# A change to a kernel

A Trainium2 kernel in Tile for eight cores. Each change is traced through the code before it is run; then its result is given, and at the end why.

## The inputs

From the reference program:

~~~python
D_MODEL = 2048
BATCH = 1
SEQ = 256
DEPTH = 1
CTX_LEN = 256
GRID_W = 64
Q_BLOCK = 128
ROPE_THETA = 10000.0
EPS = 1e-6
ADA_CHUNKS = 6
A_HEADS = 16
A_KV_HEADS = 4
A_HEAD_DIM = 128
B_HEADS = 8
B_HEAD_DIM = 64
B_V_DIM = 2 * B_HEAD_DIM
A_Q = A_HEADS * A_HEAD_DIM
A_KV = A_KV_HEADS * A_HEAD_DIM
B_QK = B_HEADS * 2 * B_HEAD_DIM
B_V = B_HEADS * B_V_DIM
KV_WIDTH = 2 * A_KV + B_QK + B_V
IN_WIDTH = KV_WIDTH + A_Q + B_QK + 2 * D_MODEL
D_FF = -(-8 * D_MODEL // (3 * 256)) * 256
kernel_name = "hybrid_gqa_diffattn_prefix_dit_block"
_drawn_inputs = setup_float32
def setup_float32(seed: int = 0) -> dict:
    key = jax.random.key(0)
    ks = jax.random.split(key, 24)
    f32 = jnp.float32
    L = DEPTH
    def w(k, shape, fan_in, s=1.0):
        return jax.random.normal(k, shape, f32) * (s * fan_in ** -0.5)
    def gain(k, shape):
        return 1.0 + 0.05 * jax.random.normal(k, shape, f32)
    return {
        'x': jax.random.normal(ks[0], (BATCH, SEQ, D_MODEL), f32),
        'c': jax.random.normal(ks[1], (BATCH, D_MODEL), f32),
        'ctx': jax.random.normal(ks[2], (BATCH, CTX_LEN, D_MODEL), f32),
        'c_ctx': jax.random.normal(ks[3], (D_MODEL,), f32),
        'w_ada': w(ks[4], (L, D_MODEL, ADA_CHUNKS * D_MODEL), D_MODEL, 0.5),
        'b_ada': 0.02 * jax.random.normal(ks[5], (L, ADA_CHUNKS * D_MODEL), f32),
        'norm1_g': gain(ks[6], (L, D_MODEL)),
        'w_in': w(ks[7], (L, D_MODEL, IN_WIDTH), D_MODEL),
        'q_norm_a': gain(ks[8], (L, A_HEAD_DIM)),
        'k_norm_a': gain(ks[9], (L, A_HEAD_DIM)),
        'q_norm_b': gain(ks[10], (L, B_HEAD_DIM)),
        'k_norm_b': gain(ks[11], (L, B_HEAD_DIM)),
        'lam_q1': 0.1 * jax.random.normal(ks[12], (L, B_HEAD_DIM), f32),
        'lam_k1': 0.1 * jax.random.normal(ks[13], (L, B_HEAD_DIM), f32),
        'lam_q2': 0.1 * jax.random.normal(ks[14], (L, B_HEAD_DIM), f32),
        'lam_k2': 0.1 * jax.random.normal(ks[15], (L, B_HEAD_DIM), f32),
        'subln_g': gain(ks[16], (L, B_V_DIM)),
        'w_br_a': w(ks[17], (L, A_Q, D_MODEL), A_Q),
        'w_br_b': w(ks[18], (L, B_V, D_MODEL), B_V),
        'w_out': w(ks[19], (L, D_MODEL, D_MODEL), D_MODEL),
        'norm2_g': gain(ks[20], (L, D_MODEL)),
        'w_ff_gate': w(ks[21], (L, D_MODEL, D_FF), D_MODEL),
        'w_ff_up': w(ks[22], (L, D_MODEL, D_FF), D_MODEL),
        'w_ff_down': w(ks[23], (L, D_FF, D_MODEL), D_FF),
    }
def setup_float32(seed=0):
    import zlib
    import numpy as np
    out = dict(_drawn_inputs(seed))
    spreads = {}
    factors = {'norm1_g': 8.0,
     'q_norm_a': 8.0,
     'k_norm_a': 8.0,
     'q_norm_b': 8.0,
     'k_norm_b': 8.0,
     'lam_q1': 8.0,
     'lam_k1': 4.166,
     'lam_q2': 64.0,
     'lam_k2': 8.0,
     'subln_g': 7.505,
     'norm2_g': 3.681}
    for name, (base, spread) in spreads.items():
        noise = np.random.default_rng([zlib.crc32(name.encode()), seed]).standard_normal(out[name].shape)
        drawn = base * np.exp(spread * noise) if base else spread * noise
        out[name] = __import__('jax').numpy.asarray(drawn.astype(out[name].dtype))
    for name, factor in factors.items():
        out[name] = (out[name] * factor).astype(out[name].dtype)
    return out
def setup_inputs():
    return {k: jnp.asarray(v).astype(jnp.bfloat16) for k, v in setup_float32(0).items()}
~~~

## The kernel

This version passes the check below. Parts that the changes do not touch are left out, as marked.

~~~python
import math
import numpy as np
import ml_dtypes
import concourse.bass as bass
from concourse import mybir
BF = mybir.dt.bfloat16
F32 = mybir.dt.float32
F16 = mybir.dt.float16
AF = mybir.ActivationFunctionType
ALU = mybir.AluOpType
AX = mybir.AxisListType
C8 = ("core_a", "core_b", "hbm")
EPS = 1e-6
# ... lines 14 to 25 left out
def _rope_tables():
    def ang(hd):
        nf = hd // 4
        freqs = (10000.0 ** (-np.arange(nf, dtype=np.float32) / nf)).astype(np.float32)
        row = np.repeat(np.arange(4, dtype=np.float32), 64)
# ... lines 31 to 37 stand in the diff
    V, A, P, T, S = nc.vector, nc.scalar, nc.gpsimd, nc.tensor, nc.sync
    SYNC = mybir.DependencyInfo(mybir.DependencyClass.Sync, mybir.DependencyReason.DATA)
    NOSYNC = mybir.DependencyInfo(mybir.DependencyClass.NoSync, mybir.DependencyReason.DATA)
    hist = []
    def wd(dst, src):
        d = S.dma_start(out=dst, in_=src)
        if len(hist) >= 8:
            tc.add_manual_dep(d.ins, hist[-LIMIT].ins.name, SYNC, reason="bound the loads in flight")
# ... lines 46 to 52 stand in the diff
    with tc.sbuf_pool(name="cst", bufs=1) as cst, \
         tc.sbuf_pool(name="ring", bufs=12) as ring, \
# ... lines 55 to 57 left out
        def bank(name="pb"):
            return psp.tile([128, 512], F32, tag="b", name=name)
        def bankp(name="pp"):
            return ppp.tile([128, 512], F32, tag="p", name=name)
        def bankb(name="pbb"):
            return psp.tile([128, 1024], BF, tag="b", name=name)
        def bankbp(name="ppb"):
            return ppp.tile([128, 1024], BF, tag="p", name=name)
        def bankh(name="pbh"):
            return psp.tile([128, 1024], F16, tag="b", name=name)
        def slot():
            return ring.tile([128, 4224], BF, tag="w", name="w")
        g1 = cst.tile([128, 8, 2, 2, 2], F32, name="g1")
        gg = cst.tile([128, 8, 2], F32, name="gg")
        bufA = cst.tile([128, 4144], BF, name="bufA")
        bufO = cst.tile([128, 8, 256], BF, name="bufO")
        bufB = cst.tile([128, 2, 8, 256], BF, name="bufB")
        hbuf = cst.tile([128, 8192], BF, name="hbuf")
        hT = hbuf[:, 0:4096].bitcast(F16).rearrange("p (k n) -> p k n", k=16)
        hcT = hbuf[:, 4096:8192].bitcast(F16).rearrange("p (k n) -> p k n", k=16)
        cg = bufA[:, 0:4096].bitcast(F16).rearrange("p (r k n) -> p r k n", r=8, k=16)
        xg = bufB[:].rearrange("p j r n -> p (j r n)").bitcast(F16).rearrange("p (r k n) -> p r k n", r=8, k=16)
        with tc.collective(replica_groups=GROUPS, shared_outs=[g1[:], gg[:], bufA[:], bufB[:], bufO[:]], sems=16) as cc:
            sem = list(cc.sems)
            def send(dst, src, pat="R p f -> S p R f", form="repeat", s=None):
                s = sem.pop(0) if s is None else s
                inc = cc.remote_dma_broadcast_einops(dst, src, remote_sem=s, **{form: pat})
                return lambda **k: cc.wait_inc(s, inc, acquire=[dst], **k)
            def bcast(*a, block=False, **k):
                send(*a, **k)(block_collective=block)
# ... lines 88 to 95 left out
            xst = sq2[:].rearrange("p j n -> p (j n)").bitcast(F16).rearrange("p (i k n) -> p i k n", i=2, k=16)
            scr = cst.tile([128, 2, 384], F32, name="scr")
            act = scr[:].rearrange("p t n -> p (t n)").bitcast(BF).rearrange("p (k n) -> p k n", k=6)
            TA = cst.tile([128, 2, 2, 2, 128], F32, name="TA")
            wl = TA[:].rearrange("p a b c d -> p (a b c d)").bitcast(BF).rearrange("p (k g c) -> p k g c", k=16, g=2)
            ident = cst.tile([128, 128], BF, name="ident")
            identh = cst.tile([128, 128], F16, name="identh")
# ... lines 103 to 109 stand in the diff
            onesb = cst.tile([1, 128], BF, name="onesb")
            svT = cst.tile([128, 62], F32, name="svT")
# ... lines 112 to 116 left out
            xo = cst.tile([128, 2, 256], BF, name="xo")
            def warm(n, bk=bankp):
                pw_ = bk("warm")
                for _ in range(n):
                    T.matmul(pw_[:], identh[:], xst[:].rearrange("p i k n -> p (i k n)")[:, 0:512], start=True, stop=True)
# ... lines 122 to 147 left out
            def coff(base, kind):
                if kind == "q":
                    return pid * 256 + base
                if kind == "h":
                    return (pid >> 1) * 128 + base
                return pid * 128 + base
# ... lines 154 to 166 left out
            with tc.manual_schedule(engines={EN.PE, EN.DVE, EN.Activation, EN.Pool, EN.SP}):
# ... lines 168 to 172 left out
                A.dma_start(out=sv[16:32, :], in_=ins["c_ctx"][:].rearrange("(k p) -> k p", p=128))
                A.dma_start(out=ident[:], in_=ident_d[:])
# ... lines 175 to 184 stand in the diff
                A.activation(th[:], svT[:, 0:32], AF.Tanh, scale=0.5)
                ssq = cst.tile([128, 2], F32, name="ssq")
# ... lines 187 to 200 left out
                for i in range(2):
# ... lines 202 to 205 left out
                    if i == 0:
                        s0 = sem.pop(0)
                        inc0 = cc.remote_dma_broadcast_einops(xg.rearrange("p r k n -> p r (k n)"), xst[:, 0, :, :].rearrange("p k n -> p (k n)"),
                                                              remote_sem=s0, repeat="R p f -> S p R f")
# ... lines 210 to 214 left out
                for ch in range(2):
                    ada_mv(wa[ch], ch, [m1[:, ch, j, :] for j in range(2)])
# ... lines 217 to 231 stand in the diff
                def modulate(hdst, src, cond):
                    for k in range(16):
                        r, j = k // 2, k % 2
                        sca, shi = A1[:, r, j, cond:cond + 1], g1[:, r, 0, j, cond:cond + 1]
                        dst, s_ = hdst[:, k, :].rearrange("p (r n) -> p r n", r=8), src[:, :, k, :]
                        if k % 3 != 2:
                            V.tensor_scalar(out=dst, in0=s_, scalar1=sca, scalar2=shi, op0=ALU.mult, op1=ALU.add)
# ... lines 239 to 247 stand in the diff
            S.dma_start(out=own[:], in_=own_d[:].rearrange("a p r -> p a r")[:, bass.ds(pid, 1), :].rearrange("p a r -> p (a r)"))
            wd(xo[:], ins["x"][0].rearrange("(t p) c -> p t c", p=128)[:, :, bass.ds(pid * 256, 256)])
            def wload(src, nk, step):
                w = slot()[:, 0:256 * nk].rearrange("p (k c) -> p k c", k=nk)
# ... lines 252 to 259 stand in the diff
            qk = cst.tile([128, 2, 5, 128], F16, name="qk")
            kc = cst.tile([128, 2, 2, 128], F16, name="kc")
            vv = cst.tile([128, 4, 2, 128], BF, name="vv")
            kT = cst.tile([128, 2, 512], F16, name="kT")
            qT = cst.tile([128, 4, 256], F16, name="qT")
            P.memset(qT[:, 2:4, :], 0.0)
            oT = cst.tile([128, 3, 256], BF, name="oT")
            def f_tile(n, name):
                return tmp.tile([128, 384], F32, tag="f", bufs=7, name=name)[:, 0:n]
            def sums(parts, n, width, mid=None):
                sj = tmp.tile([128, 384], F32, tag="sj", bufs=2, name="sj")[:, 0:n * width]
                A.activation(sj, parts, AF.Square, scale=width ** -0.5)
                ms = tmp.tile([128, 4], F32, tag="ms", bufs=4, name="ms")
                V.reduce_sum(ms[:, 0:n], sj.rearrange("p (n w) -> p n w", n=n), axis=AX.X)
                V.tensor_scalar(out=ms[:, 0:n], in0=ms[:, 0:n], scalar1=EPS, scalar2=None, op0=ALU.add)
                rr = tmp.tile([128, 4], F32, tag="rr", bufs=6, name="rr")
# ... lines 276 to 281 left out
            A2 = cst.tile([128, 2], F32, name="A2")
            xso0 = cst.tile([128, 256], BF, name="xso0")
# ... lines 284 to 330 stand in the diff
                V.tensor_scalar(out=gm[:], in0=ad[:, 0, :, 0], scalar1=0.5, scalar2=None, op0=ALU.mult)
                V.scalar_tensor_tensor(out=A2[:], in0=ad[:, 2, :, 0], scalar=1.0, in1=svT[:, 48:50], op0=ALU.add, op1=ALU.mult)
# ... lines 333 to 340 left out
            def fill(us):
                while us > 0:
                    us -= step()
            def fill_to(n):
                while done[0] < n and step() < 9:
                    pass
# ... lines 347 to 352 left out
                def score(self):
                    for qt, inst, rq in self.insts:
                        ps = self.bf("sc")
                        T.matmul(ps[:], qT[:, inst, 128 * qt:128 * qt + 128], kT[:, inst // 2, :], start=True, stop=True)
                        self.ps.append(ps)
# ... lines 358 to 370 left out
                def recip(self, i):
                    rc = tmp.tile([128, 1], F32, tag="rc", bufs=8, name="rc")
                    V.reciprocal(rc[:], self.sm[i][:])
                    self.rc[i] = rc
                def trans(self, i):
                    self.pt[i] = self.bb("pT")
                    for m in range(4):
                        T.transpose(self.pt[i][:, m * 128:m * 128 + 128], self.pr[i][:, 128 * m:128 * m + 128], ident[:])
                def copy(self, i, eng):
                    st = tmp.tile([128, 512], BF, tag="st", bufs=4, name="st")
                    (V.tensor_copy if eng is V else A.copy)(st[:], self.pt[i][:, 0:512])
                    self.st[i] = st
                def out(self, i):
                    self.po[i] = self.bf("po")
                    for m in range(4):
                        T.matmul(self.po[i][:, 0:128], self.st[i][:, m * 128:m * 128 + 128], vv[:, m, self.vidx, :], start=(m == 0), stop=(m == 3))
            def attend(B, f, after):
# ... lines 388 to 411 left out
                B.out(2)
                fill(f[5])
# ... lines 414 to 428 stand in the diff
                    V.tensor_scalar(out=gq[:, o:o + w_], in0=pgv[0][:, o:o + w_], scalar1=s_, scalar2=None, op0=ALU.mult)
                A.activation(sg[:], pgv[0][:, 384:512], AF.Copy, scale=0.8)
                TB = cst.tile([128, 2, 2, 2, 64], F32, name="TB")
                wait_c()
                modulate(hcT, cg, 1)
                def tables(tb, half, base, segs):
                    for rt in range(2):
                        cosv, sinv = rope[:, rt, base:base + half], rope[:, rt, base + half:base + 2 * half]
                        for i, o in segs:
                            g_ = gq[:, o:o + 2 * half]
                            V.tensor_tensor(out=tb[:, rt, 0, i, :].rearrange("p (h d) -> p h d", h=2), in0=cosv.unsqueeze(1).to_broadcast([128, 2, half]),
# ... lines 440 to 446 stand in the diff
                V.tensor_tensor(out=lp[:], in0=lv[:, 0:4:2, :], in1=lv[:, 1:4:2, :], op=ALU.mult)
                ls = cst.tile([128, 2], F32, name="ls")
                V.reduce_sum(ls[:], lp[:], axis=AX.X)
                A.activation(ls[:], ls[:], AF.Exp)
# ... lines 451 to 461 stand in the diff
                ms = cst.tile([128, 16], F32, name="msb")
                rr = cst.tile([128, 16], F32, name="rrb")
# ... lines 464 to 487 left out
                kg = f_tile(256, "kg")
# ... lines 489 to 510 left out
                for rt in range(2):
                    T.transpose(pk[:, rt * 128:rt * 128 + 128], kc[:, rt, 1, :], identh[:])
                V.tensor_copy(kT[:, 1, :], pk[:, 0:512])
# ... lines 514 to 552 stand in the diff
                    nl = tmp.tile([128, 1], F32, tag="nl", name="nl")
                    V.tensor_tensor(out=nl[:], in0=B.rc[2 * g + 1][:], in1=nlam[:], op=ALU.mult)
# ... lines 555 to 558 left out
                    so = tmp.tile([128, 1], F32, tag="so", name="so")
# ... lines 560 to 562 left out
                def diff_r(o1, so):
                    V.tensor_scalar(out=so[:], in0=so[:], scalar1=EPS, scalar2=None, op0=ALU.add)
                    ro = tmp.tile([128, 1], F32, tag="ro", name="ro")
                    P.tensor_tensor(out=ro[:], in0=so[:], in1=mhalf[:, 0:1], op=ALU.pow)
                    return o1, ro
                def diff_out(o1, ro):
                    ob = tmp.tile([128, 128], BF, tag="ob", name="ob")
                    V.scalar_tensor_tensor(out=ob[:], in0=o1[:], scalar=ro[:], in1=sg[:], op0=ALU.mult, op1=ALU.mult)
# ... lines 571 to 679 stand in the diff
                def merge(t):
                    pbb = bankp("pbb")
                    for j in range(2):
                        for r in range(8):
                            T.matmul(pbb[:, 128 * j:128 * j + 128], wbb[:, r, 128 * j:128 * j + 128], bufO[:, r, 128 * t:128 * t + 128], start=(r == 0), stop=(r == 7))
# ... lines 685 to 700 stand in the diff
                def out_proj(t):
                    pw = bankp("pw")
# ... lines 703 to 712 left out
                    if t == 0:
                        bcast(bx[0].rearrange("p r j c -> p r (j c)"), xso0[:])
                        sent5.append(cc.last_trigger)
# ... lines 716 to 726 stand in the diff
            P.tensor_copy(identf[:], ident[:])
            drs = cst.tile([128, 2, 128], F32, name="drs")
# ... lines 729 to 760 left out
            for d in hist[-4:]:
                tc.add_manual_dep(d.ins, sent4[1].ins.name, SYNC, reason="the exchange of the merged rows goes ahead of the loads")
# ... lines 763 to 773 left out
            for d in hist[n0:n0 + 4]:
                tc.add_manual_dep(d.ins, sent5[0].ins.name, SYNC, reason="the exchange of the rows goes ahead of the loads")
# ... lines 776 to 794 left out
            def ff_ev(pg):
                for f, pb in pg.items():
# ... lines 797 to 801 left out
                    for i, b_ in enumerate((pgt, pup)):
                        c_ = V.tensor_copy(bs[0:n, i:i + 1], b_[:, 256:257])
                        tc.add_manual_dep(c_.ins, rBc[0].ins.name, NOSYNC, reason="the row scales come first")
# ... lines 805 to 818 left out
            for i, (k0, n, w) in enumerate(last_cols):
# ... lines 820 to 823 left out
                tc.add_manual_dep(c_.ins, evs[-1].ins.name, NOSYNC, reason="the earlier columns come first")
# ... lines 825 to 869 left out
            def scatter(t, hs):
                s_, inc = sem.pop(0), 0
                for h in hs:
                    inc += cc.remote_dma_broadcast_einops(bi[:, t, h, :, :], pT[:, t, h, :, :], remote_sem=s_, rearrange="R p S f -> S p R f")
                return lambda: cc.wait_inc(s_, inc, acquire=[bi[:, t, h, :, :] for h in hs], block_collective=False)
            def gather(t, hs, wait):
                wait()
                s_, inc = sem.pop(0), 0
                for h in hs:
# ... lines 879 to 882 left out
                    inc += cc.remote_dma_broadcast_einops(bo[:, t, h, :, :], fin[:, t, h, :], remote_sem=s_, repeat="R p f -> S p R f")
                cc.wait_inc(s_, inc, acquire=[bo[:, t, h, :, :] for h in hs], block_collective=False)
# ... lines 885 to 897 left out
~~~

## The check

Each version is built for the chip and then run in the instruction-level simulator with its race detector on. The run must end, and the outputs must be finite and agree with the reference within bounds. A version can fail by a data race, a semaphore race, a deadlock, NaN or inf, wrong values, a read of memory that it has not written, or a refusal by the build. The simulator fills memory that was never written with NaN and refuses most reads of bytes that still belong to an earlier tile. Tile gives a tile its slot at its first write; tiles of one tag take their slots in the order in which the code first writes them, while other ready work may be reordered; a deadlock over slots is found when the kernel is built.

## Change 1, to the kernel above

~~~diff
--- before.py
+++ after.py
@@ -31,7 +31,7 @@
         col = np.tile(np.arange(64, dtype=np.float32), 4)
         return np.concatenate([row[:, None] * freqs, col[:, None] * freqs], axis=-1)
     a, b = ang(128), ang(64)
-    t = np.concatenate([np.cos(a), np.sin(a), np.cos(b), np.sin(b)], axis=-1).astype(np.float32)
+    t = np.concatenate([np.cos(a), np.sin(a), np.cos(b), np.sin(b)], axis=-1).astype(np.float16)
     return np.ascontiguousarray(t.reshape(2, 128, 192).transpose(1, 0, 2))
 def kernel(tc, ins, outs):
     nc = tc.nc
@@ -46,7 +46,6 @@
         hist.append(d)
         return d
     ident_d = nc.inline_tensor(np.eye(128, dtype=np.float32).astype(ml_dtypes.bfloat16), "ident_const")
-    identh_d = nc.inline_tensor(np.eye(128, dtype=np.float16), "identh_const")
     grp_d = nc.inline_tensor(np.kron(np.eye(32, dtype=np.float32), np.ones((4, 4), dtype=np.float32)), "grp_const")
     own_d = nc.inline_tensor(np.repeat(np.eye(8, dtype=np.float32)[:, None, :], 128, axis=1), "own_const")
     rope_d = nc.inline_tensor(_rope_tables(), "rope_const")
@@ -103,7 +102,7 @@
             grp = cst.tile([128, 128], F32, name="grp")
             mhalf = cst.tile([128, 16], F32, name="mhalf")
             ones = cst.tile([128, 128], F32, name="ones")
-            rope = scr[:].rearrange("p t n -> p (t n)")[:, 0:384].rearrange("p (t n) -> p t n", t=2)
+            rope = scr[:].rearrange("p t n -> p (t n)")[:, 0:192].bitcast(F16).rearrange("p (t n) -> p t n", t=2)
             gv = cst.tile([1, 768], BF, name="gv")
             gq = cst.tile([128, 384], F32, name="gq")
             sg = cst.tile([128, 128], F32, name="sg")
@@ -175,10 +174,10 @@
                 A.dma_start(out=xc[:, 1, :], in_=ins["ctx"][0].rearrange("n (q d) -> (n q) d", q=4))
                 A.activation(th[:, 0:1], mhalf[:, 0:1], AF.Tanh)
                 P.dma_start(out=grp[:], in_=grp_d[:])
-                P.dma_start(out=identh[:], in_=identh_d[:])
                 P.dma_start(out=sv[32:48, :], in_=ins["norm1_g"][0].rearrange("(k p) -> k p", p=128))
                 for nm, o, w_ in (('q_norm_a', 0, 128), ('k_norm_a', 128, 128), ('q_norm_b', 256, 64), ('k_norm_b', 320, 64), ('subln_g', 384, 128), ('lam_q1', 512, 64), ('lam_k1', 576, 64)):
                     P.dma_start(out=gv[:, o:o + w_], in_=ins[nm][:, :])
+                V.tensor_copy(identh[:], ident[:])
                 pv = bankb()
                 T.transpose(pv[:, 0:32], sv[0:32, :], ident[0:32, 0:32])
                 V.tensor_copy(svT[:, 0:32], pv[:, 0:32])
@@ -217,15 +216,20 @@
                 inc0 += cc.remote_dma_broadcast_einops(g1[:].rearrange("p r a b c -> p r (a b c)"), m1[:].rearrange("p a b c -> p (a b c)"),
                                                        remote_sem=s0, repeat="R p f -> S p R f")
                 warm(10)
-                dB = load_wi(SEGB, wB, 384, ((0, 8),), 4)
-                load_wi(SEGB, wB, 384, ((8, 4),), 4)
-                S.dma_start(out=rope, in_=rope_d[:])
-                load_wi(SEGB, wB, 384, ((12, 4),), 4)
-                for d in dB[:4]:
+                dA = load_wi(SEGA, wA, 512, ((0, 8), ), 4)
+                wA1 = slot()[:, 0:4096].rearrange("p (k c) -> p k c", k=8)
+                for k in range(8):
+                    wA[8 + k] = wA1[:, k, :]
+                for a in (0, 4):
+                    for o, w_, base, kind in SEGA:
+                        wd(wA1[:, a:a + 4, o:o + w_], win[:, 8 + a:12 + a, bass.ds(coff(base, kind), w_)])
+                    if a == 0:
+                        S.dma_start(out=rope, in_=rope_d[:])
+                for d in dA[:4]:
                     tc.add_manual_dep(d.ins, m1_done[-1].ins.name, SYNC, reason="the first exchanges go ahead of the loads")
                 cc.wait_inc(s0, inc0, acquire=[g1[:], bufB[:]])
                 wait_c = send(cg.rearrange("p r k n -> p r (k n)"), xst[:, 1, :, :].rearrange("p k n -> p (k n)"))
-                tc.add_manual_dep(cc.last_trigger.ins, dB[3].ins.name, SYNC, reason="the first loads go ahead of the exchange of ctx")
+                tc.add_manual_dep(cc.last_trigger.ins, dA[2].ins.name, SYNC, reason="the first loads go ahead of the exchange of ctx")
                 V.scalar_tensor_tensor(out=A1[:], in0=g1[:, :, 1, :, :], scalar=1.0,
                                        in1=n1g.rearrange("p (r j) -> p r j", r=8).unsqueeze(3).to_broadcast([128, 8, 2, 2]),
                                        op0=ALU.add, op1=ALU.mult)
@@ -239,9 +243,9 @@
                         else:
                             A.activation(dst, s_, AF.Identity, bias=shi, scale=sca)
                 modulate(hT, xg, 0)
-            load_wi(SEGA, wA, 512, ((0, 8), (8, 8)), 4)
+            load_wi(SEGB, wB, 384, ((0, 8), (8, 8)), 4)
             wgt = [slot()[:, 0:4096].rearrange("p (k c) -> p k c", k=16) for _ in range(2)]
-            for ab in (1, 0):
+            for ab in (0, 1):
                 for k in range(0, 16, 4):
                     wd(wgt[ab][:, k:k + 4, :], win[:, k:k + 4, bass.ds(pid * 256 + GT[ab], 256)])
             own = cst.tile([128, 8], F32, name="own")
@@ -252,8 +256,8 @@
                 for k in range(0, nk, step):
                     wd(w[:, k:k + step, :], src[0].rearrange("(k p) c -> p k c", p=128)[:, k:k + step, :])
                 return w
+            wba = wload(ins["w_br_a"], 16, 4)
             wbb = wload(ins["w_br_b"], 8, 4)
-            wba = wload(ins["w_br_a"], 16, 4)
             for ch in (2, 3, 4):
                 wa[ch] = load_ada(ch)
             wot = wload(ins["w_out"], 16, 4)
@@ -284,47 +288,58 @@
             xso1 = cst.tile([128, 262], BF, name="xso1")
             xso = [xso0[:].rearrange("p (j c) -> p j c", j=2), xso1[:, 0:258].rearrange("p (j c) -> p j c", j=2)]
             xoT = cst.tile([128, 2, 256], BF, name="xoT")
-            pA, pCA, pbb, mbs = [], [], [], []
+            pB, pCB, mas = [], [], []
+            bA = bufA[:, 0:4096].rearrange("p (t r h n) -> p t r h n", t=2, r=8, h=2)
             def steps():
-                for rt in range(2):
-                    pA.append(bank("pa"))
-                for rt, ks in ((0, range(0, 8)), (1, range(0, 8)), (0, range(8, 16)), (1, range(8, 16))):
-                    for k in ks:
-                        T.matmul(pA[rt][:], hT[:, k, 128 * rt:128 * rt + 128], wA[k][:, 0:512], start=(k == 0), stop=(k == 15))
-                        yield 0.263
-                for kv in range(2):
-                    pb = bankp("pca")
-                    pCA.append(pb)
-                    for rt in range(2):
-                        for k in range(16):
-                            T.matmul(pb[:, 128 * rt:128 * rt + 128], hcT[:, k, 128 * rt:128 * rt + 128],
-                                     wA[k][:, 256 + 128 * kv:384 + 128 * kv], start=(k == 0), stop=(k == 15))
-                            yield 0.066
-                def gate(ab, j, after=None):
-                    pg = bankp("pg")
-                    for k in range(16):
-                        T.matmul(pg[:, 0:256], wgt[ab][:, k, 128 * j:128 * j + 128], hT[:, k, :], start=(k == 0), stop=(k == 15))
-                        if k < 15:
-                            yield 0.131
-                    A.activation(tg[:, ab, j, :], pg[:, 0:256], AF.Tanh, scale=0.5)
-                    yield 0.131
-                for j in range(2):
-                    yield from gate(1, j)
+                for _ in range(2):
+                    pB.append(bankp("pb"))
+                    pCB.append(bankp("pcb"))
+                for k0 in range(0, 16, 4):
+                    for h_, pb, n in ((hT, pB, 384), (hcT, pCB, 256)):
+                        for k in range(k0, k0 + 4):
+                            for rt in range(2):
+                                T.matmul(pb[rt][:, 0:n], h_[:, k, 128 * rt:128 * rt + 128], wB[k][:, 0:n], start=(k == 0), stop=(k == 15))
+                                yield n * 0.000513
                 mvs = [(ch, j, k) for ch in range(2, 5) for j in range(2) for k in range(16)]
                 pm = []
                 def matvec(n):
                     for _ in range(n):
-                        if not mvs:
-                            return
                         ch, j, k = mvs.pop(0)
                         if not pm:
-                            pm.append(bankp("pm"))
+                            pm.append(bank("pm"))
                         o = 4 * ch + 2 * j
                         T.matmul(pm[0][:, o:o + 2], wa[ch][:, k, 128 * j:128 * j + 128], sc[:, k, :], start=(k == 0), stop=(k == 15))
+                for ab in range(2):
+                    for j in range(2):
+                        pg = bank("pg")
+                        for k in range(16):
+                            T.matmul(pg[:, 0:256], wgt[ab][:, k, 128 * j:128 * j + 128], hT[:, k, :], start=(k == 0), stop=(k == 15))
+                            if k < 15:
+                                yield 0.131
+                        A.activation(tg[:, ab, j, :], pg[:, 0:256], AF.Tanh, scale=0.5)
+                        yield 0.131
+                for t in range(2):
+                    pba = bank("pba")
+                    for j in range(2):
+                        for r in range(8):
+                            for hd in range(2):
+                                T.matmul(pba[:, 128 * j:128 * j + 128], wba[:, 2 * r + hd, 128 * j:128 * j + 128], bA[:, t, r, hd, :],
+                                         start=(r == 0 and hd == 0), stop=(r == 7 and hd == 1))
+                                yield 0.066
+                    ma = f_tile(256, "ma")
+                    V.scalar_tensor_tensor(out=ma.rearrange("p (j n) -> p j n", j=2), in0=tg[:, 0, :, 128 * t:128 * t + 128], scalar=1.0,
+                                           in1=pba[:, 0:256].rearrange("p (j n) -> p j n", j=2), op0=ALU.add, op1=ALU.mult)
+                    mas.append(ma)
+                    yield 0.0
+                pxo = bankb("pxo")
                 for j in range(2):
-                    for _ in gate(0, j):
-                        matvec(3)
-                        yield 0.21
+                    for t in range(2):
+                        T.transpose(pxo[:, 256 * j + 128 * t:256 * j + 128 * t + 128], xo[:, t, 128 * j:128 * j + 128], ident[:])
+                V.tensor_copy(xoT[:].rearrange("p a b -> p (a b)"), pxo[:, 0:512])
+                yield 0.3
+                for _ in range(12):
+                    matvec(8)
+                    yield 0.2
                 for ch in range(2, 5):
                     V.tensor_tensor(out=ad[:, ch - 2, :, :], in0=pm[0][:, 4 * ch:4 * ch + 4].rearrange("p (j c) -> p j c", j=2),
                                     in1=svT[:, 50 + ch:57 + ch:6].unsqueeze(2).to_broadcast([128, 2, 2]), op=ALU.add)
@@ -414,15 +429,15 @@
                 B.out(3)
                 after(1)
             with tc.manual_schedule(engines={EN.PE, EN.DVE, EN.Activation, EN.Pool}):
-                pB = [bankp("pb") for _ in range(2)]
-                pCB = [bankp("pcb") for _ in range(2)]
-                def proj_B(k0, lat):
-                    h_, pb, n = (hT, pB, 384) if lat else (hcT, pCB, 256)
+                pA = [bank("pa") for _ in range(2)]
+                pCA = [bank("pca") for _ in range(2)]
+                def proj_A(k0, lat):
+                    h_, pb, c0 = (hT, pA, 0) if lat else (hcT, pCA, 256)
                     for k in range(k0, k0 + 4):
                         for rt in range(2):
-                            T.matmul(pb[rt][:, 0:n], h_[:, k, 128 * rt:128 * rt + 128], wB[k][:, 0:n], start=(k == 0), stop=(k == 15))
-                proj_B(0, 1)
-                pgv = [bank("pgv") for _ in range(2)]
+                            T.matmul(pb[rt][:, 0:512 - c0], h_[:, k, 128 * rt:128 * rt + 128], wA[k][:, c0:512], start=(k == 0), stop=(k == 15))
+                proj_A(0, 1)
+                pgv = [bankp("pgv") for _ in range(2)]
                 T.matmul(pgv[0][:], onesb[:], gv[:, 0:512], start=True, stop=True)
                 T.matmul(pgv[1][:, 0:256], onesb[:], gv[:, 512:768], start=True, stop=True)
                 for o, w_, s_ in ((0, 128, 128 ** -0.5), (128, 128, 1.0), (256, 64, 64 ** -0.5), (320, 64, 1.0)):
@@ -440,7 +455,7 @@
                                             in1=g_.rearrange("p (h d) -> p h d", h=2), op=ALU.mult)
                             V.scalar_tensor_tensor(out=tb[:, rt, 1, i, 0:half], in0=sinv, scalar=-1.0, in1=g_[:, half:2 * half], op0=ALU.mult, op1=ALU.mult)
                             V.tensor_tensor(out=tb[:, rt, 1, i, half:2 * half], in0=sinv, in1=g_[:, 0:half], op=ALU.mult)
-                tables(TB, 32, 128, ((0, 320), (1, 256)))
+                tables(TA, 64, 0, ((0, 0), (1, 128)))
                 lv = tmp.tile([128, 384], F32, tag="f", bufs=7, name="lv")[:, 0:256].rearrange("p (a b) -> p a b", a=4)
                 V.tensor_copy(lv[:].rearrange("p a b -> p (a b)"), pgv[1][:, 0:256])
                 lp = tmp.tile([128, 384], F32, tag="f", bufs=7, name="lp")[:, 0:128].rearrange("p (a b) -> p a b", a=2)
@@ -451,11 +466,118 @@
                 nlam = cst.tile([128, 1], F32, name="nlam")
                 V.tensor_tensor(out=nlam[:], in0=ls[:, 1:2], in1=ls[:, 0:1], op=ALU.subtract)
                 V.tensor_scalar(out=nlam[:], in0=nlam[:], scalar1=-0.2, scalar2=None, op0=ALU.add)
-                tables(TA, 64, 0, ((0, 0), (1, 128)))
-                proj_B(4, 1)
-                warm(4, bank)
+                proj_A(4, 1)
+                warm(4)
                 for k0, lat in ((0, 0), (4, 0), (8, 1), (8, 0), (12, 1), (12, 0)):
-                    proj_B(k0, lat)
+                    proj_A(k0, lat)
+                msa = cst.tile([128, 12], F32, name="msa")
+                rra = cst.tile([128, 12], F32, name="rra")
+                def sq_A(rt):
+                    sj = tmp.tile([128, 384], F32, tag="sj", bufs=2, name="sj")
+                    for u in range(3):
+                        A.activation(sj[:, 0:128], pA[rt][:, 128 * u:128 * u + 128], AF.Square, scale=128 ** -0.5, accum_out=msa[:, 4 * rt + u:4 * rt + u + 1])
+                def rope_A(rt):
+                    a3 = pA[rt][:, 0:384].rearrange("p (u d) -> p u d", u=3)
+                    t1a = f_tile(384, "t1a").rearrange("p (u d) -> p u d", u=3)
+                    t2a = f_tile(384, "t2a").rearrange("p (u d) -> p u d", u=3)
+                    V.tensor_tensor(out=t1a[:, 2, :], in0=a3[:, 2, :], in1=TA[:, rt, 0, 1, :], op=ALU.mult)
+                    V.tensor_tensor(out=t1a[:, 0:2, :], in0=a3[:, 0:2, :], in1=TA[:, rt, 0, 0:1, :].to_broadcast([128, 2, 128]), op=ALU.mult)
+                    for h in range(2):
+                        lo, hi = 64 * h, 64 * h + 64
+                        so, sh = 64 - 64 * h, 128 - 64 * h
+                        V.tensor_tensor(out=t2a[:, 2, lo:hi], in0=a3[:, 2, so:sh], in1=TA[:, rt, 1, 1, lo:hi], op=ALU.mult)
+                        V.tensor_tensor(out=t2a[:, 0:2, lo:hi], in0=a3[:, 0:2, so:sh], in1=TA[:, rt, 1, 0:1, lo:hi].to_broadcast([128, 2, 64]), op=ALU.mult)
+                    return t1a, t2a
+                def pow_A(lo, hi):
+                    V.tensor_scalar(out=msa[:, lo:hi], in0=msa[:, lo:hi], scalar1=EPS, scalar2=None, op0=ALU.add)
+                    P.tensor_tensor(out=rra[:, lo:hi], in0=msa[:, lo:hi], in1=mhalf[:, 0:hi - lo], op=ALU.pow)
+                def sum_A(t1a, t2a):
+                    x3 = f_tile(384, "x3").rearrange("p (u d) -> p u d", u=3)
+                    V.tensor_tensor(out=x3, in0=t1a, in1=t2a, op=ALU.add)
+                    return x3
+                sq_A(0)
+                r1 = rope_A(1)
+                pow_A(0, 3)
+                r0 = rope_A(0)
+                sq_A(1)
+                sjc = f_tile(256, "sjc")
+                for rt in range(2):
+                    A.activation(sjc[:, 0:128], pCA[rt][:, 0:128], AF.Square, scale=128 ** -0.5, accum_out=msa[:, 8 + rt:9 + rt])
+                pow_A(4, 7)
+                x30 = sum_A(*r0)
+                x31 = sum_A(*r1)
+                pow_A(8, 10)
+                for u in range(3):
+                    A.activation(qk[:, 0, u, :], x30[:, u, :], AF.Copy, scale=rra[:, u:u + 1])
+                kg = f_tile(256, "kg")
+                for rt in range(2):
+                    V.tensor_tensor(out=kg[:, 128 * rt:128 * rt + 128], in0=pCA[rt][:, 0:128], in1=gq[:, 128:256], op=ALU.mult)
+                V.tensor_tensor(out=qk[:, 1, 0:3, :], in0=x31, in1=rra[:, 4:7].unsqueeze(2).to_broadcast([128, 3, 128]), op=ALU.mult)
+                V.tensor_tensor(out=kc[:, :, 0, :], in0=kg.rearrange("p (r d) -> p r d", r=2),
+                                in1=rra[:, 8:10].unsqueeze(2).to_broadcast([128, 2, 128]), op=ALU.mult)
+                for rt in range(2):
+                    A.copy(vv[:, 2 + rt, 0, :], pA[rt][:, 384:512])
+                    A.copy(vv[:, rt, 0, :], pCA[rt][:, 128:256])
+                fill(3.0)
+                pka = bankh("pka")
+                for u in range(3):
+                    o = (512, 768, 256)[u]
+                    T.transpose(pka[:, o:o + 128], qk[:, 0, u, :], identh[:])
+                fill(0.3)
+                for u in range(3):
+                    o = (640, 896, 384)[u]
+                    T.transpose(pka[:, o:o + 128], qk[:, 1, u, :], identh[:])
+                for rt in range(2):
+                    T.transpose(pka[:, rt * 128:rt * 128 + 128], kc[:, rt, 0, :], identh[:])
+                V.tensor_copy(kT[:, 0, :], pka[:, 0:512])
+                A.copy(qT[:, 0:2, :].rearrange("p a b -> p (a b)"), pka[:, 512:1024])
+                fill(0.6)
+                BA = Attn([(qt, hd, None) for qt in range(2) for hd in range(2)], 0, bank, bankb)
+                def heads(qt):
+                    poa = bankb("poa")
+                    oas = []
+                    for hd in range(2):
+                        oa = tmp.tile([128, 128], BF, tag="oa", bufs=4, name="oa")
+                        if hd == 0:
+                            V.tensor_scalar(out=oa[:], in0=BA.po[2 * qt + hd][:, 0:128], scalar1=BA.rc[2 * qt + hd][:], scalar2=None, op0=ALU.mult)
+                        else:
+                            A.activation(oa[:], BA.po[2 * qt + hd][:, 0:128], AF.Copy, scale=BA.rc[2 * qt + hd][:])
+                        oas.append(oa)
+                    fill(0.3)
+                    for hd in range(2):
+                        T.transpose(poa[:, 128 * hd:128 * hd + 128], oas[hd][:], ident[:])
+                    V.tensor_copy(oT[:, qt, :], poa[:, 0:256])
+                    bcast(bufA[:, 2048 * qt:2048 * qt + 2048].rearrange("p (r b) -> p r b", r=8), oT[:, qt, :])
+                BA.score()
+                for i in range(3):
+                    BA.soft(i)
+                fill(0.8)
+                BA.trans(0)
+                BA.copy(0, V)
+                fill(0.4)
+                BA.trans(1)
+                BA.copy(1, V)
+                BA.soft(3)
+                BA.recip(0)
+                BA.recip(1)
+                BA.out(0)
+                fill(0.3)
+                BA.out(1)
+                fill(0.2)
+                BA.trans(2)
+                heads(0)
+                BA.copy(2, V)
+                fill(0.3)
+                BA.trans(3)
+                BA.copy(3, A)
+                BA.recip(2)
+                BA.recip(3)
+                BA.out(2)
+                fill(0.5)
+                BA.out(3)
+                heads(1)
+                tables(TB, 32, 128, ((0, 320), (1, 256)))
+                fill_to(64)
                 x4 = [pB[rt][:, 0:384].rearrange("p (u s d) -> p u s d", u=3, s=2)[:, 0:3:2, :, :] for rt in range(2)]
                 sjs = [tmp.tile([128, 384], F32, tag="sj", bufs=2, name="sj")[:, 0:256] for _ in range(2)]
                 sjc = f_tile(256, "sjc")
@@ -514,39 +636,6 @@
                 A.copy(qT[0:64, 2, :], pk[0:64, 512:768])
                 A.copy(qT[64:128, 3, :], pk[64:128, 512:768])
                 fill(0.9)
-                def rows_A(rt):
-                    a3 = pA[rt][:, 0:384].rearrange("p (u d) -> p u d", u=3)
-                    if rt:
-                        cp = f_tile(384, "cp")
-                        A.copy(cp, pA[rt][:, 0:384])
-                        a3 = cp.rearrange("p (u d) -> p u d", u=3)
-                    t1a = f_tile(384, "t1a").rearrange("p (u d) -> p u d", u=3)
-                    t2a = f_tile(384, "t2a").rearrange("p (u d) -> p u d", u=3)
-                    V.tensor_tensor(out=t1a[:, 2, :], in0=a3[:, 2, :], in1=TA[:, rt, 0, 1, :], op=ALU.mult)
-                    V.tensor_tensor(out=t1a[:, 0:2, :], in0=a3[:, 0:2, :], in1=TA[:, rt, 0, 0:1, :].to_broadcast([128, 2, 128]), op=ALU.mult)
-                    for h in range(2):
-                        lo, hi = 64 * h, 64 * h + 64
-                        so, sh = 64 - 64 * h, 128 - 64 * h
-                        V.tensor_tensor(out=t2a[:, 2, lo:hi], in0=a3[:, 2, so:sh], in1=TA[:, rt, 1, 1, lo:hi], op=ALU.mult)
-                        V.tensor_tensor(out=t2a[:, 0:2, lo:hi], in0=a3[:, 0:2, so:sh], in1=TA[:, rt, 1, 0:1, lo:hi].to_broadcast([128, 2, 64]), op=ALU.mult)
-                    sj = tmp.tile([128, 384], F32, tag="sj", bufs=2, name="sj")
-                    ms = tmp.tile([128, 4], F32, tag="ms", bufs=4, name="ms")
-                    for u in range(3):
-                        A.activation(sj[:, 0:128], a3[:, u, :], AF.Square, scale=128 ** -0.5, accum_out=ms[:, u:u + 1])
-                    A.copy(vv[:, 2 + rt, 0, :], pA[rt][:, 384:512])
-                    return ms, t1a, t2a
-                def rows_A1(rt, ms, t1a, t2a):
-                    V.tensor_scalar(out=ms[:, 0:3], in0=ms[:, 0:3], scalar1=EPS, scalar2=None, op0=ALU.add)
-                    rr = tmp.tile([128, 4], F32, tag="rr", bufs=6, name="rr")
-                    P.tensor_tensor(out=rr[:, 0:3], in0=ms[:, 0:3], in1=mhalf[:, 0:3], op=ALU.pow)
-                    return rr, t1a, t2a
-                def rows_A2(rt, rr, t1a, t2a):
-                    x3 = f_tile(384, "x3").rearrange("p (u d) -> p u d", u=3)
-                    (V if rt else P).tensor_tensor(out=x3, in0=t1a, in1=t2a, op=ALU.add)
-                    return x3, rr
-                def rows_A3(rt, x3, rr):
-                    for u in range(3):
-                        A.activation(qk[:, rt, u, :], x3[:, u, :], AF.Copy, scale=rr[:, u:u + 1])
                 B = Attn([(qt, 2 + s, rr[:, 8 + 2 * qt + s:9 + 2 * qt + s]) for qt in range(2) for s in range(2)], 1, bankp, bankbp)
                 def diff(g):
                     V_o = [B.po[2 * g][:, 0:128], B.po[2 * g + 1][:, 0:128]]
@@ -571,109 +660,18 @@
                     return ob
                 ds = []
                 def after_B(g):
-                    if g == 0:
-                        fill_to(24)
-                        ds.append(rows_A(0))
-                        ds.append(diff(0))
-                        a0 = rows_A1(0, *ds[0])
-                        ds.append(rows_A2(0, *a0))
-                        ds.append(diff_r(*ds[1]))
-                    else:
-                        ds.append(diff(1))
+                    ds.append(diff_r(*diff(g)))
                 attend(B, (1.2, 0.5, 0.5, 0.5, 0.5, 0.5), after_B)
-                d1 = diff_r(*ds[4])
-                ob0 = diff_out(*ds[3])
-                fill_to(32)
-                a1 = rows_A(1)
-                rows_A3(0, *ds[2])
-                ob1 = diff_out(*d1)
-                a1 = rows_A1(1, *a1)
-                fill_to(64)
-                kg = f_tile(256, "kg")
-                sj = tmp.tile([128, 384], F32, tag="sj", bufs=2, name="sj")
-                ms = tmp.tile([128, 4], F32, tag="ms", bufs=4, name="ms")
-                for rt in range(2):
-                    A.activation(sj[:, 0:128], pCA[0][:, 128 * rt:128 * rt + 128], AF.Square, scale=128 ** -0.5, accum_out=ms[:, rt:rt + 1])
-                a1 = rows_A2(1, *a1)
-                V.tensor_scalar(out=ms[:, 0:2], in0=ms[:, 0:2], scalar1=EPS, scalar2=None, op0=ALU.add)
-                rr = tmp.tile([128, 4], F32, tag="rr", bufs=6, name="rr")
-                P.tensor_tensor(out=rr[:, 0:2], in0=ms[:, 0:2], in1=mhalf[:, 0:2], op=ALU.pow)
-                V.tensor_tensor(out=kg.rearrange("p (n d) -> p n d", d=128), in0=pCA[0][:, 0:256].rearrange("p (n d) -> p n d", d=128),
-                                in1=gq[:, 128:256].unsqueeze(1).to_broadcast([128, 2, 128]), op=ALU.mult)
-                rows_A3(1, *a1)
-                fill_to(64 + 32)
+                obs = [diff_out(*ds[g]) for g in range(2)]
                 fill(1.0)
                 pob = bankb("pob")
-                T.transpose(pob[:, 0:128], ob0[:], ident[:])
-                T.transpose(pob[:, 128:256], ob1[:], ident[:])
+                for g in range(2):
+                    T.transpose(pob[:, 128 * g:128 * g + 128], obs[g][:], ident[:])
                 A.copy(oT[:, 2, :], pob[:, 0:256])
-                wait_o = send(bufO[:], oT[:, 2, :])
-                pka = bankh("pka")
-                for u in range(3):
-                    o = (512, 768, 256)[u]
-                    T.transpose(pka[:, o:o + 128], qk[:, 0, u, :], identh[:])
-                fill(1.2)
-                for u in range(3):
-                    o = (640, 896, 384)[u]
-                    T.transpose(pka[:, o:o + 128], qk[:, 1, u, :], identh[:])
-                V.tensor_tensor(out=kc[:, :, 0, :], in0=kg.rearrange("p (r d) -> p r d", r=2),
-                                in1=rr[:, 0:2].unsqueeze(2).to_broadcast([128, 2, 128]), op=ALU.mult)
-                A.copy(qT[:, 0:2, :].rearrange("p a b -> p (a b)"), pka[:, 512:1024])
-                fill(0.9)
-                for rt in range(2):
-                    T.transpose(pka[:, rt * 128:rt * 128 + 128], kc[:, rt, 0, :], identh[:])
-                V.tensor_copy(kT[:, 0, :], pka[:, 0:512])
-                A.copy(vv[:, 0:2, 0, :], pCA[1][:, 0:256].rearrange("p (r d) -> p r d", r=2))
-                fill(0.6)
-                wait_o(block_collective=True)
-                B = Attn([(qt, hd, None) for qt in range(2) for hd in range(2)], 0, bank, bankb)
-                def heads(qt):
-                    poa = bankb("poa")
-                    oas = []
-                    for hd in range(2):
-                        oa = tmp.tile([128, 128], BF, tag="oa", bufs=4, name="oa")
-                        if hd == 0:
-                            V.tensor_scalar(out=oa[:], in0=B.po[2 * qt + hd][:, 0:128], scalar1=B.rc[2 * qt + hd][:], scalar2=None, op0=ALU.mult)
-                        else:
-                            A.activation(oa[:], B.po[2 * qt + hd][:, 0:128], AF.Copy, scale=B.rc[2 * qt + hd][:])
-                        oas.append(oa)
-                    fill(0.3)
-                    for hd in range(2):
-                        T.transpose(poa[:, 128 * hd:128 * hd + 128], oas[hd][:], ident[:])
-                    V.tensor_copy(oT[:, qt, :], poa[:, 0:256])
-                    bcast(bufA[:, 2048 * qt:2048 * qt + 2048].rearrange("p (r b) -> p r b", r=8), oT[:, qt, :])
-                B.score()
-                for i in range(3):
-                    B.soft(i)
-                fill(0.8)
-                B.trans(0)
-                B.copy(0, V)
-                fill(0.4)
-                B.trans(1)
-                B.copy(1, V)
-                B.soft(3)
-                B.recip(0)
-                B.recip(1)
-                B.out(0)
-                fill(0.3)
-                B.out(1)
-                fill(0.2)
-                B.trans(2)
-                heads(0)
-                B.copy(2, V)
-                fill(0.3)
-                B.trans(3)
-                B.copy(3, A)
-                B.recip(2)
-                B.recip(3)
-                B.out(2)
-                fill(0.5)
-                B.out(3)
-                heads(1)
+                bcast(bufO[:], oT[:, 2, :])
                 fill_to(10000)
                 mg = cst.tile([128, 2, 2, 128], BF, name="mg")
                 xn_ = cst.tile([128, 2, 2, 128], BF, name="xnew")
-                bA = bufA[:, 0:4096].rearrange("p (t r h n) -> p t r h n", t=2, r=8, h=2)
                 bB = bufB[:].rearrange("p t r (j n) -> p t r j n", j=2)
                 bx = [bufA[:, 0:2048].rearrange("p (r j c) -> p r j c", r=8, j=2), bufA[:, 2048:4144].rearrange("p (r c) -> p r c", r=8)[:, :, 0:258].rearrange("p r (j c) -> p r j c", j=2)]
                 sent4 = []
@@ -685,16 +683,7 @@
                     mb = f_tile(256, "mb")
                     V.scalar_tensor_tensor(out=mb.rearrange("p (j n) -> p j n", j=2), in0=tg[:, 1, :, 128 * t:128 * t + 128], scalar=1.0,
                                            in1=pbb[:, 0:256].rearrange("p (j n) -> p j n", j=2), op0=ALU.add, op1=ALU.mult)
-                    pba = bank("pba")
-                    for j in range(2):
-                        for r in range(8):
-                            for hd in range(2):
-                                T.matmul(pba[:, 128 * j:128 * j + 128], wba[:, 2 * r + hd, 128 * j:128 * j + 128], bA[:, t, r, hd, :],
-                                         start=(r == 0 and hd == 0), stop=(r == 7 and hd == 1))
-                    ma = f_tile(256, "ma")
-                    V.scalar_tensor_tensor(out=ma.rearrange("p (j n) -> p j n", j=2), in0=tg[:, 0, :, 128 * t:128 * t + 128], scalar=1.0,
-                                           in1=pba[:, 0:256].rearrange("p (j n) -> p j n", j=2), op0=ALU.add, op1=ALU.mult)
-                    V.tensor_tensor(out=mg[:, t, :, :].rearrange("p j n -> p (j n)"), in0=ma, in1=mb, op=ALU.add)
+                    V.tensor_tensor(out=mg[:, t, :, :].rearrange("p j n -> p (j n)"), in0=mas[t], in1=mb, op=ALU.add)
                     bcast(bufB[:, t, :, :], mg[:, t, :, :].rearrange("p j n -> p (j n)"))
                     sent4.append(cc.last_trigger)
                 sent5 = []
@@ -716,11 +705,6 @@
                     A.activation(sqb[:, :, 128 * t:128 * t + 128], xn_[:, t, :, :], AF.Square, scale=2048 ** -0.5)
                 merge(0)
                 merge(1)
-                pxo = bankb("pxo")
-                for j in range(2):
-                    for t in range(2):
-                        T.transpose(pxo[:, 256 * j + 128 * t:256 * j + 128 * t + 128], xo[:, t, 128 * j:128 * j + 128], ident[:])
-                V.tensor_copy(xoT[:].rearrange("p a b -> p (a b)"), pxo[:, 0:512])
                 out_proj(0)
                 out_proj(1)
             identf = cst.tile([128, 128], F32, name="identf")
~~~

### Trace

1. Diff, hunk by hunk.
   - `_rope_tables` returns float16; `rope` becomes the first 192 F32 words of `scr`, viewed as F16.
   - `identh_d` and its DMA go; `V.tensor_copy(identh[:], ident[:])` comes in.
   - Load order: SEGA (slot 1 by `load_wi`, slot 2 by hand as `wA1`, with the rope DMA on S between its two halves), then SEGB in two slots, `wgt` 0 then 1, `wba` before `wbb`. Manual edges move from `dB` to `dA`.
   - `steps()` now projects B into `pB`/`pCB` (tag "p"), then does gates, `pba` and `mas`, `xoT`, and matvecs (tag "b").
   - The main body projects A into `pA`/`pCA` (tag "b"); `pgv` moves to "p".
   - A attention runs first and broadcasts `bufA`; B attention follows and broadcasts `bufO`; `wait_o(block_collective=True)` goes.
   - `merge` reads `mas[t]`; `pxo` leaves the tail. New `msa`, `rra`.

2. Rope shape: 192 F32 are 384 F16, and t=2 gives 192 per row tile, matching the (2, 128, 192) table transposed to 128x2x192. Source and destination are both F16. The Trainium skill says a cast during DMA needs GpSimd; `S.dma_start(out=rope, in_=rope_d[:])` makes no cast. Readers are VectorE products with F32 output. Rounding is at most about 5e-4 relative, the size of the F16 rounding `qk` already takes. `act` shares `scr`, but the last rope reader, `tables(TB, ...)`, still precedes the MLP.

3. Is `identh` written before its first reader? The copy stands on VectorE before `pv`; `warm` and the F16 transposes come later in the text, and `ident` arrives by the ACT-queue DMA above. Values 0 and 1 are exact.

4. `wA1`: 4096 columns, viewed 8x512. Trip a=0 writes rows 0:4 from `win[:, 8:12]`; a=4 writes rows 4:8 from `win[:, 12:16]`. `wA[8 + k]`, k=0..7, names entries 8..15, and `proj_A(12, ...)` reads 12..15. The container `wA` is created in left-out lines. `dA[2]` needs three loads: one 8-row group with step 4 gives two per segment, and q, k, v are three segments by the column use, so about six.

5. Ring, 12 slots. In first-write order: wa0, wa1, wA x2, wB x2, wgt x2, wba, wbb, wa2, wa3 make 12. wa4 and `wot` take the slots of wa0 and wa1, whose only printed use is the early `ada_mv`. The earlier version used one more slot (SEGB in three), so no circle forms.

6. Generator count: 4 blocks x 2 sources x 4 k x 2 rt = 64 yields. Each matmul precedes its yield, so `fill_to(64)` ends with k=15 of both sources issued. Could earlier fills run past it and read `bA` before the heads are sent? Projection cost is 32 x 0.197 + 32 x 0.131 = 10.5. Fills before `fill_to(64)`: 3.0+0.3+0.6+0.8+0.4+0.3+0.2+0.3+0.5, plus 0.3 in each `heads`, total 6.7. So gates (steps 65 to 128) and `pba` (from 129) fall after `heads(1)`, and their reads follow the acquire of `bufA`.

7. PSUM. Tag "b": `pA` two, `pCA` two. The pool sizes are in left-out lines; the earlier code held four "p" accumulators (`pB`, `pCB`), and two `pA` plus two `pgv` in "b", so four of each agrees with eight banks. `pgv` and `warm` use "p", and `pgv` is read out before `fill(3.0)` first writes `pB`. All reads of `pA`/`pCA` stand before `pka`. `B` in "p" begins after the `pB`/`pCB` reads; gates, `pm` and `pob` need about three of "b". Each projection accumulator has its own bank, so no `start` clears another's bits there, and groups that share a bank, such as those of `pm` (96 matvecs = 12 x 8), run one after another, finished data being kept.

8. Tag "f", 7 slots, A phase: `lv`, `lp`, r1's two, r0's two, `sjc` fill seven. `x30` needs one of `lv`/`lp`, whose VectorE readers are earlier; `x31` takes the other; `kg` follows the sums, which free r0 and r1. At the tail `mas` holds two and `mb` one. "rc" is 4 + 4 = 8 of 8. Both `ob` tiles are live together, as before. No circle.

9. Values. `pA` columns: q 0:256, k 256:384, v 384:512; `pCA` starts at 256, so k is 0:128 and v 128:256, as `kg` and the `vv` copies use. `msa` ranges 0:3, 4:7, 8:10 match the accumulators and `rra` readers. `pka` offsets 512/640 and 768/896 fill `qT` per head; 256/384 follow context in `kT`. ScalarE and VectorE reads of one `pA` bank are ordered by the bank tracking. GpSimd's pow touches only SBUF.

10. The removed wait. `wait_o` made a core hold data from every peer before sending heads into `bufA`. Now `heads(0)` writes peers' `bufA[:, 0:2048]`, bytes they read as `cg` in `modulate(hcT, cg, 1)`. Could a fast core overwrite a slow peer's `cg`? Data alone no longer orders it: `wait_c()` proves only that peers sent. The destination, however, is a declared shared output, and a collective carries ready signals that peers wait for; on each core the `cg` reads stand before its `heads(0)` bcast of the same bytes, so that core's ready signal follows them. Emission of the signal is inside the collective helper, not printed, so this closes on the model rather than on a kernel line.

11. Later exchanges: `bx[0]` overwrites `bufA` only after merged rows from all cores arrive, and each `mg` needs `mas[t]`, thus that core's `bA` reads. `bufO` has no earlier contents to overwrite. The semaphore count is unchanged: one for `bufO`, two for heads. `TA` is last read in `rope_A`, before `wl`.

12. Weighing: shapes, slots, banks and program order all close, and no certain fault was met. The riskiest access is the early remote write into `bufA` over `cg`, closed by the ready signal tied to `send`'s destination; should that not hold, a data race would be first. The forecast is a pass.

Verdict before the run: it passes the check (chance of passing: 75 in 100).

### Result

The version failed with a data race.

~~~text
concourse.bass_interp.WorkerRaceCondition: Worker process crashed during simulation: 1 (exit code 1), 2 (exit code 1), 3 (exit code 1), 4 (exit code 1), 5 (exit code 1), 6 (exit code 1), 7 (exit code 1), 8 (exit code 1)
Worker 1 raised bass_rust.RaceCondition: Multi-core race on bufA_111: prior op issued by core 0, current op issued by core 2 (detected on core 0)
WRITE(bufA_111) without proper synchronization with prior op READ(bufA_111) which is core 0 DVE instruction #36, but this WRITE is only synchronized with core 0 DVE instructions through #19.
Prior Instruction I-423 : DVE TensorScalarPtr wait:S[DMAHOSTGEN3_88]>=16 out=[dt.float16@hbuf_114_set+4096:[[8192, 128], [1, 256]]] in=[dt.float16@bufA_111_set:[[4144, 128], [512, 8], [1, 32]], dt.float32@A1_137_set+1:[[32, 128], [1, 1]], dt.float32@g1_109_set+1:[[64, 128], [1, 1]]] op0=AluOpType.mult reverse0=False op1=AluOpType.add reverse1=False apply_transpose=False is_tensor_scalar_addr=False is_scalar_tensor_tensor=False is_tensor_tensor_scan=False negate_second_output=False  update:S[DVE_88]++1 layer=timed_kernel
Current Instruction I-697 :  PL RemoteDMABroadcastHostgenTriggerAnt wait:S[DVE_88]>=95 out=[dt.bfloat16@bufA_111_set:[[4144, 128], [1, 2048]]] in=[dt.bfloat16@oT_391_set:[[768, 128], [1, 256]]] contiguous_bytes=512 remote_sem=103 remote_sem_name=collective_2_88 local_sem_update=SyncUpdate(sync_type='semaphore', id=117, ant_name='DMAHOSTGEN0_88', update_mode='sem-add-imm', update_value=16, update_reg=None) src_stride_d=0 src_stride_i=262144 src_stride_j=0 dst_stride_s=512 dst_stride_i=262144 dst_stride_j=0 dim_i=128 dim_j=1 dst_shared=False cce=0 cce_dtype=0 replica_group_size=8 port_peer_only= [cut]
Prior Instruction Traceback:
File "kernel.py", line 448, in kernel
modulate(hcT, cg, 1)
File "kernel.py", line 242, in modulate
V.tensor_scalar(out=dst, in0=s_, scalar1=sca, scalar2=shi, op0=ALU.mult, op1=ALU.add)
~~~

## Trying a fix

Step 10 names this overwrite: core 2's I-697 from `heads(0)` writes core 0's `bufA`, ordered through DVE #19, before I-423 (#36). No ready signal covers it. Sending `heads(0)` to `bufO` with a blocking wait restores the handshake without another semaphore; other data use `bufA` afterwards.

~~~diff
--- before.py
+++ after.py
@@ -290,5 +290,7 @@
             xoT = cst.tile([128, 2, 256], BF, name="xoT")
             pB, pCB, mas = [], [], []
-            bA = bufA[:, 0:4096].rearrange("p (t r h n) -> p t r h n", t=2, r=8, h=2)
+            bA = [bufO[:].rearrange("p r (h n) -> p r h n", h=2), bufA[:, 0:2048].rearrange("p (r h n) -> p r h n", r=8, h=2)]
+            hA = [bufO[:], bufA[:, 0:2048].rearrange("p (r b) -> p r b", r=8)]
+            bO = bufA[:, 2048:4096].rearrange("p (r b) -> p r b", r=8)
             def steps():
                 for _ in range(2):
@@ -324,5 +326,5 @@
                         for r in range(8):
                             for hd in range(2):
-                                T.matmul(pba[:, 128 * j:128 * j + 128], wba[:, 2 * r + hd, 128 * j:128 * j + 128], bA[:, t, r, hd, :],
+                                T.matmul(pba[:, 128 * j:128 * j + 128], wba[:, 2 * r + hd, 128 * j:128 * j + 128], bA[t][:, r, hd, :],
                                          start=(r == 0 and hd == 0), stop=(r == 7 and hd == 1))
                                 yield 0.066
@@ -548,5 +550,5 @@
                         T.transpose(poa[:, 128 * hd:128 * hd + 128], oas[hd][:], ident[:])
                     V.tensor_copy(oT[:, qt, :], poa[:, 0:256])
-                    bcast(bufA[:, 2048 * qt:2048 * qt + 2048].rearrange("p (r b) -> p r b", r=8), oT[:, qt, :])
+                    bcast(hA[qt], oT[:, qt, :], block=(qt == 0))
                 BA.score()
                 for i in range(3):
@@ -669,5 +671,5 @@
                     T.transpose(pob[:, 128 * g:128 * g + 128], obs[g][:], ident[:])
                 A.copy(oT[:, 2, :], pob[:, 0:256])
-                bcast(bufO[:], oT[:, 2, :])
+                bcast(bO, oT[:, 2, :])
                 fill_to(10000)
                 mg = cst.tile([128, 2, 2, 128], BF, name="mg")
@@ -680,5 +682,5 @@
                     for j in range(2):
                         for r in range(8):
-                            T.matmul(pbb[:, 128 * j:128 * j + 128], wbb[:, r, 128 * j:128 * j + 128], bufO[:, r, 128 * t:128 * t + 128], start=(r == 0), stop=(r == 7))
+                            T.matmul(pbb[:, 128 * j:128 * j + 128], wbb[:, r, 128 * j:128 * j + 128], bO[:, r, 128 * t:128 * t + 128], start=(r == 0), stop=(r == 7))
                     mb = f_tile(256, "mb")
                     V.scalar_tensor_tensor(out=mb.rearrange("p (j n) -> p j n", j=2), in0=tg[:, 1, :, 128 * t:128 * t + 128], scalar=1.0,
~~~

Each `heads(0)` send follows its core's `cg` reads, so the blocking wait orders both later writes into `bufA`. Semaphores and space stay unchanged. `bx[0]` covers rows read before any `mg`; `bx[1]` covers B rows read before `mg` of t=1, likely what `out_proj(1)` consumes. Left-out aliases of `bufO` and a second fault hidden behind the first remain the risk; a pass is likelier. Chance of passing: 77 in 100.

The patched version passed the check.

The pass confirms that the race is gone and that the swapped buffers give right values; the patched version was not run on a chip. The patch cures the fault by real order between cores. It puts a blocking wait back: after its own `heads(0)` send, Pool waits for every core's before the later sends. No Pool work is printed between that send and the `bcast` in `heads(1)`, and that `bcast` is the first send that needs the wait. That `out_proj(1)` reads the merged rows of t=1 was a guess at left-out lines.

## Why change 1 failed

A push into a peer needs an order from that peer's last read of the bytes to the sender's trigger. Before the change it came from `wait_o(block_collective=True)`: a Pool wait for every core's `bufO` push, which follows that core's `hcT` projections and so its `cg` reads, and which held the later head sends. The change removed it.

On a chip only the checker objects, as far as the printed lines show: core 0's read needs ctx and the VectorE work ahead of it, whereas core 2 still has projections and attention to run; that margin is not run and nothing enforces it.

The trace in hindsight. Step 10 went wrong. It asked the right question and answered half correctly ("`wait_c()` proves only that peers sent"). It then closed on "that core's ready signal follows them", with no printed line that waits for such a signal. `send` only calls `remote_dma_broadcast_einops` and returns a `wait_inc` lambda; `bcast` uses `block=False`, so it does not by itself hold a later send into other bytes. Listing what core 2 receives from core 0 between the ctx push and `heads(0)` would have given nothing, because the first push after the `cg` reads is core 0's own `heads(0)`. The patched version turns that push into the handshake. Step 12 repeated the assumption.

Step 6 misadds: 3.0+0.3+0.6+0.8+0.4+0.3+0.2+0.3+0.5 is 6.4, and two 0.3 fills in `heads` make 7.0, not 6.7. It stays below 10.5, so its conclusion holds.

To carry over. When a change reorders exchanges or drops a blocking wait, take each push into a reused shared buffer and find a message that every peer sends after its last read of those bytes and that the sender waits for, directly or through other cores, before its trigger. Data that the peer sent before that read does not order it.
